# Mixer norm of the first token half: sum of squares and broadcast moved from TensorE and PSUM to VectorE transposes and DRAM round trips

A Trainium2 kernel in Tile, reviewed for correctness before it was run.

## The reference

~~~python
import jax
import jax.numpy as jnp
from jax import lax
import numpy as np
D_MODEL = 1024
BATCH = 1
SEQ = 1024
DEPTH = 1
CHUNK = 64
Q_BLOCK = 128
HEAD_DIM = 64
FOX_HEADS = 8
DSA_HEADS = 8
IDX_HEADS = 8
IDX_DIM = 32
TOPK_MAX = 256
ROPE_THETA = 500000.0
ROPE_FRACTION = 4
D_FF = 2816
N_SUBLAYERS = 3
NORM_EPS = 1e-6
FOX_WIDTH = FOX_HEADS * HEAD_DIM
DSA_WIDTH = DSA_HEADS * HEAD_DIM
IN_SIZES = (FOX_WIDTH, FOX_WIDTH, FOX_WIDTH, FOX_HEADS, DSA_WIDTH, HEAD_DIM, HEAD_DIM, IDX_HEADS * IDX_DIM, IDX_DIM, IDX_HEADS, D_MODEL, D_MODEL)
D_IN = sum(IN_SIZES)
kernel_name = 'hybrid_fox_dsa_macaron_block'
def rms_norm(x, g):
    xf = x.astype(jnp.float32)
    y = xf * lax.rsqrt(jnp.mean(xf * xf, axis=-1, keepdims=True) + NORM_EPS)
    return (y * g.astype(jnp.float32)).astype(x.dtype)
def modulate(x, g, shift, scale):
    return rms_norm(x, g) * (1 + scale[:, None, :]) + shift[:, None, :]
def swiglu(h, w1, w3, w2):
    return (jax.nn.silu(h @ w1) * (h @ w3)) @ w2
def rope_tables(positions, rot_dim):
    inv_freq = ROPE_THETA ** (-jnp.arange(0, rot_dim, 2, dtype=jnp.float32) / rot_dim)
    ang = positions.astype(jnp.float32)[..., None] * inv_freq
    return jnp.cos(ang), jnp.sin(ang)
def partial_rope(x, cos, sin):
    half = cos.shape[-1]
    x1 = x[..., :half].astype(jnp.float32)
    x2 = x[..., half:2 * half].astype(jnp.float32)
    r1 = (x1 * cos - x2 * sin).astype(x.dtype)
    r2 = (x2 * cos + x1 * sin).astype(x.dtype)
    return jnp.concatenate([r1, r2, x[..., 2 * half:]], axis=-1)
def fox_attention(q, k, v, log_f):
    B, S, H, dh = q.shape
    F = jnp.cumsum(log_f.astype(jnp.float32), axis=1).transpose(0, 2, 1)
    kpos = jnp.arange(S)
    scale = dh ** -0.5
    def block(i):
        qs = i * Q_BLOCK
        qb = lax.dynamic_slice_in_dim(q, qs, Q_BLOCK, axis=1)
        Fq = lax.dynamic_slice_in_dim(F, qs, Q_BLOCK, axis=2)
        s = jnp.einsum('bqhd,bkhd->bhqk', qb, k, preferred_element_type=jnp.float32) * scale
        s = s + Fq[..., None] - F[:, :, None, :]
        qpos = qs + jnp.arange(Q_BLOCK)
        mask = kpos[None, :] <= qpos[:, None]
        s = jnp.where(mask[None, None], s, -jnp.inf)
        p = jax.nn.softmax(s, axis=-1)
        return jnp.einsum('bhqk,bkhd->bqhd', p.astype(v.dtype), v)
    out = lax.map(block, jnp.arange(S // Q_BLOCK))
    return out.transpose(1, 0, 2, 3, 4).reshape(B, S, H, dh)
def dsa_attention(q, k, v, iq, ik, iw, top_k):
    B, S, H, dh = q.shape
    kchunk = jnp.arange(S) // CHUNK
    scale = dh ** -0.5
    idx_scale = IDX_DIM ** -0.5
    def block(i):
        qs = i * Q_BLOCK
        qb = lax.dynamic_slice_in_dim(q, qs, Q_BLOCK, axis=1)
        iqb = lax.dynamic_slice_in_dim(iq, qs, Q_BLOCK, axis=1)
        iwb = lax.dynamic_slice_in_dim(iw, qs, Q_BLOCK, axis=1)
        qchunk = (qs + jnp.arange(Q_BLOCK)) // CHUNK
        admissible = kchunk[None, :] <= qchunk[:, None]
        dots = jnp.einsum('bqhd,bkd->bqhk', iqb, ik, preferred_element_type=jnp.float32) * idx_scale
        score = jnp.einsum('bqh,bqhk->bqk', iwb.astype(jnp.float32), jax.nn.relu(dots))
        score = jnp.where(admissible[None], score, -jnp.inf)
        _, sel = lax.top_k(score, top_k)
        kg = jax.vmap(lambda kb, ib: kb[ib])(k, sel)
        vg = jax.vmap(lambda vb, ib: vb[ib])(v, sel)
        valid = (sel // CHUNK) <= qchunk[None, :, None]
        s = jnp.einsum('bqhd,bqkd->bhqk', qb, kg, preferred_element_type=jnp.float32) * scale
        s = jnp.where(valid[:, None], s, -jnp.inf)
        p = jax.nn.softmax(s, axis=-1)
        return jnp.einsum('bhqk,bqkd->bqhd', p.astype(vg.dtype), vg)
    out = lax.map(block, jnp.arange(S // Q_BLOCK))
    return out.transpose(1, 0, 2, 3, 4).reshape(B, S, H, dh)
def hybrid_mixer(h, w_in, fox_f_bias, fox_qk_g, dsa_qk_g, w_br_fox, w_br_dsa, w_out, rope_a, rope_i, top_k):
    B, S, _ = h.shape
    cos_a, sin_a = rope_a
    cos_i, sin_i = rope_i
    z = h @ w_in
    split_points = [int(p) for p in np.cumsum(IN_SIZES)[:-1]]
    (fq, fk, fv, ff, dq, dk, dv, iq, ik, iw, ga, gb) = jnp.split(z, split_points, axis=-1)
    fq = rms_norm(fq.reshape(B, S, FOX_HEADS, HEAD_DIM), fox_qk_g[0])
    fk = rms_norm(fk.reshape(B, S, FOX_HEADS, HEAD_DIM), fox_qk_g[1])
    fv = fv.reshape(B, S, FOX_HEADS, HEAD_DIM)
    log_f = jax.nn.log_sigmoid(ff.astype(jnp.float32) + fox_f_bias.astype(jnp.float32))
    ya = fox_attention(fq, fk, fv, log_f).reshape(B, S, FOX_WIDTH)
    dq = partial_rope(rms_norm(dq.reshape(B, S, DSA_HEADS, HEAD_DIM), dsa_qk_g[0]), cos_a[:, :, None, :], sin_a[:, :, None, :])
    dk = partial_rope(rms_norm(dk, dsa_qk_g[1]), cos_a, sin_a)
    iq = partial_rope(iq.reshape(B, S, IDX_HEADS, IDX_DIM), cos_i[:, :, None, :], sin_i[:, :, None, :])
    ik = partial_rope(ik, cos_i, sin_i)
    iw = iw * (IDX_HEADS ** -0.5)
    yb = dsa_attention(dq, dk, dv, iq, ik, iw, top_k).reshape(B, S, DSA_WIDTH)
    merged = jax.nn.sigmoid(ga) * (ya @ w_br_fox) + jax.nn.sigmoid(gb) * (yb @ w_br_dsa)
    return merged @ w_out
def setup_inputs(seed: int = 0) -> dict:
    key = jax.random.key(seed)
    ks = jax.random.split(key, 24)
    L = DEPTH
    def nrm(k, shape, fan_in, gain=1.0):
        return jax.random.normal(k, shape, jnp.float32) * (gain * fan_in ** -0.5)
    x = jax.random.normal(ks[0], (BATCH, SEQ, D_MODEL), jnp.float32)
    c = jax.random.normal(ks[1], (BATCH, D_MODEL), jnp.float32)
    offsets = jax.random.randint(ks[2], (BATCH, 1), 0, 1024) * CHUNK
    positions = (offsets + jnp.arange(SEQ, dtype=jnp.int32)[None, :]).astype(jnp.int32)
    ada_w = nrm(ks[3], (L, D_MODEL, 3 * N_SUBLAYERS * D_MODEL), D_MODEL, 0.5)
    ada_b = 0.02 * jax.random.normal(ks[4], (L, 3 * N_SUBLAYERS * D_MODEL), jnp.float32)
    norm_g = 1.0 + 0.05 * jax.random.normal(ks[5], (L, N_SUBLAYERS, D_MODEL), jnp.float32)
    ffn1_w1 = nrm(ks[6], (L, D_MODEL, D_FF), D_MODEL)
    ffn1_w3 = nrm(ks[7], (L, D_MODEL, D_FF), D_MODEL)
    ffn1_w2 = nrm(ks[8], (L, D_FF, D_MODEL), D_FF)
    w_in = nrm(ks[9], (L, D_MODEL, D_IN), D_MODEL)
    fox_f_bias = 2.0 + 0.1 * jax.random.normal(ks[10], (L, FOX_HEADS), jnp.float32)
    fox_qk_g = 1.0 + 0.05 * jax.random.normal(ks[11], (L, 2, HEAD_DIM), jnp.float32)
    dsa_qk_g = 1.0 + 0.05 * jax.random.normal(ks[12], (L, 2, HEAD_DIM), jnp.float32)
    w_br_fox = nrm(ks[13], (L, FOX_WIDTH, D_MODEL), FOX_WIDTH)
    w_br_dsa = nrm(ks[14], (L, DSA_WIDTH, D_MODEL), DSA_WIDTH)
    w_out = nrm(ks[15], (L, D_MODEL, D_MODEL), D_MODEL)
    ffn2_w1 = nrm(ks[16], (L, D_MODEL, D_FF), D_MODEL)
    ffn2_w3 = nrm(ks[17], (L, D_MODEL, D_FF), D_MODEL)
    ffn2_w2 = nrm(ks[18], (L, D_FF, D_MODEL), D_FF)
    return {'x': x, 'c': c, 'positions': positions, 'ada_w': ada_w, 'ada_b': ada_b,
            'norm_g': norm_g, 'ffn1_w1': ffn1_w1, 'ffn1_w3': ffn1_w3, 'ffn1_w2': ffn1_w2,
            'w_in': w_in, 'fox_f_bias': fox_f_bias, 'fox_qk_g': fox_qk_g, 'dsa_qk_g': dsa_qk_g,
            'w_br_fox': w_br_fox, 'w_br_dsa': w_br_dsa, 'w_out': w_out,
            'ffn2_w1': ffn2_w1, 'ffn2_w3': ffn2_w3, 'ffn2_w2': ffn2_w2}
def reference(x, c, positions, ada_w, ada_b, norm_g, ffn1_w1, ffn1_w3, ffn1_w2, w_in, fox_f_bias, fox_qk_g, dsa_qk_g, w_br_fox, w_br_dsa, w_out, ffn2_w1, ffn2_w3, ffn2_w2):
    B, S, _ = x.shape
    top_k = min(TOPK_MAX, S // 4)
    rope_a = rope_tables(positions, HEAD_DIM // ROPE_FRACTION)
    rope_i = rope_tables(positions, IDX_DIM // ROPE_FRACTION)
    cond = jax.nn.silu(c)
    for l in range(DEPTH):
        mod = (cond @ ada_w[l] + ada_b[l]).reshape(B, N_SUBLAYERS, 3, D_MODEL)
        h = modulate(x, norm_g[l, 0], mod[:, 0, 0], mod[:, 0, 1])
        x = x + 0.5 * mod[:, 0, 2][:, None, :] * swiglu(h, ffn1_w1[l], ffn1_w3[l], ffn1_w2[l])
        h = modulate(x, norm_g[l, 1], mod[:, 1, 0], mod[:, 1, 1])
        y = hybrid_mixer(h, w_in[l], fox_f_bias[l], fox_qk_g[l], dsa_qk_g[l], w_br_fox[l], w_br_dsa[l], w_out[l], rope_a, rope_i, top_k)
        x = x + mod[:, 1, 2][:, None, :] * y
        h = modulate(x, norm_g[l, 2], mod[:, 2, 0], mod[:, 2, 1])
        x = x + 0.5 * mod[:, 2, 2][:, None, :] * swiglu(h, ffn2_w1[l], ffn2_w3[l], ffn2_w2[l])
    return x
_drawn_inputs = setup_inputs
def setup_inputs(seed=0):
    import zlib
    import numpy as np
    out = dict(_drawn_inputs(seed))
    spreads = {}
    factors = {'ada_b': 3.705, 'norm_g': 4.454, 'fox_f_bias': 64.0, 'fox_qk_g': 8.0, 'dsa_qk_g': 8.0}
    for name, (base, spread) in spreads.items():
        noise = np.random.default_rng([zlib.crc32(name.encode()), seed]).standard_normal(out[name].shape)
        drawn = base * np.exp(spread * noise) if base else spread * noise
        out[name] = jnp.asarray(drawn.astype(out[name].dtype))
    for name, factor in factors.items():
        out[name] = (out[name] * factor).astype(out[name].dtype)
    return out
~~~

## The kernel before

This version passed the check below.

Parts that the change does not touch are left out, as marked.

~~~python
from bisect import insort
from contextlib import ExitStack
from itertools import islice
import re
import numpy as np
import concourse.bass as bass
import concourse.tile as tile
from concourse import mybir
F32 = mybir.dt.float32
F32R = mybir.dt.float32r
BF16 = mybir.dt.bfloat16
U32 = mybir.dt.uint32
I32 = mybir.dt.int32
U16 = mybir.dt.uint16
AF = mybir.ActivationFunctionType
ALU = mybir.AluOpType
AX = mybir.AxisListType
PSUM = bass.MemoryType.PSUM
DRAM = bass.MemoryType.DRAM
D = 1024
T = 1024
FF = 2816
NF = FF // 128
H = 512
EPS = 1e-6
BIG = 1e30
NEG = -3e38
TOPK = 256
INV_A = [500000.0 ** (-i / 16) for i in range(0, 16, 2)]
INV_I = [500000.0 ** (-i / 8) for i in range(0, 8, 2)]
class K:
    pass
WIDTH = {BF16: 2, U16: 2}
# ... lines 34 to 46 left out
class Pairs:
# ... lines 48 to 51 left out
    def tile(self, shape, dt, name, **_):
        if self.rest is None:
            t = self.p.tile([128, T], dt, name=name, **self.kw)
# ... lines 55 to 109 left out
class LateTile(View):
# ... lines 111 to 115 left out
    def real(self):
        if self.t is None:
# ... lines 118 to 126 left out
            self.t = self.pool.p.tile(self.full, self.dt, **kw)
        return self.t
class LatePool:
    def __init__(self, plan, p, space, own):
        self.plan, self.p, self.space, self.own = plan, p, space, own
    def tile(self, shape, dt, in_turn=False, **kw):
        t = LateTile(self, shape, dt, kw)
        t.in_turn = in_turn
# ... lines 135 to 137 left out
    def lay(self, *tags):
        for tag, n, dt, bufs in tags:
            for i in range(bufs):
                self.p.tile([128, n], dt, tag=f"{tag}{i}", name=tag, bufs=1)
# ... lines 142 to 147 left out
LOG = []
WARM, KEEP = 36, 8
HOLDS, TOP = (0.0, 0.1), 4
class Plan:
    ENGINES = ("tensor", "vector", "scalar", "gpsimd", "sync")
# ... lines 153 to 389 left out
    LEAVE = {"tensor": 0.177, "vector": 0.096, "scalar": 0.12, "gpsimd": 0.045, "sync": 0.0}
    ENTER = {"tensor": 0.044, "vector": 0.022, "scalar": 0.023, "gpsimd": 0.1, "sync": 0.016}
# ... lines 392 to 413 left out
    def replay(self, order, free, wire):
        free, end, half, port, first = dict(free), {}, False, {"vector": 0.0, "gpsimd": 0.0}, 0.0
        self.starts = starts = {}
        for _, _, t, e, _ in order:
# ... lines 418 to 423 left out
            if t.port:
                s = max(s, port["gpsimd" if e == "vector" else "vector"])
            d = self.takes(t)
            if e == "tensor":
                if t.op == "transpose" or not t.half:
                    late = s > at + 0.001
                    if half:
                        s = max(s, at + 0.093)
                        late = True
                    half = False
                    if late and t.op == "matmul":
                        d += 0.1
                    over = 0.0
                elif t.paired:
                    over = first
                else:
# ... lines 440 to 447 left out
                end[t] = s + d + over + self.LEAVE[e]
            elif e == "sync":
                wire = max(wire, s + 1.3) + t.bytes / 345e3
                end[t] = wire + 1.7
# ... lines 452 to 466 left out
    SLACK = 5.0
    def flush(self, keep=(), pulls=(), tail=0.0):
        for x in keep:
            x.tile.uses += 1
# ... lines 471 to 475 left out
        def back(st):
            for t, (t.left, t.ready) in zip(tasks, st[0]):
                t.placed = False
            for x, (x.uses, x.slot, e, w) in zip(tiles, st[1]):
                for n, v in (("end", e), ("written", w)):
# ... lines 481 to 487 left out
        def plan(exact, f, hold, due=None, late=0.0):
# ... lines 489 to 498 left out
            return [(cost, order, state(), free, self.starts, {t: t.needs for t in tasks}, f)]
        plans = plan(True, 1.0, 0.0) + plan(False, 1.0, 0.05)
        for f in pulls:
            plans += plan(True, f, 0.0)
# ... lines 503 to 530 left out
def split(k, hi, lo, src, act=True):
# ... lines 532 to 536 left out
    nc.vector.tensor_sub(lo, src, hi.bitcast(F32))
def mm3(k, out, w_hi, w_lo, m_hi, m_lo, start, stop, onto=False):
    mm = k.nc.tensor.matmul
    kw = dict(skip_group_check=True) if onto else {}
    mm(out, w_hi, m_hi, start=start and not onto, stop=False, **kw)
    mm(out, w_hi, m_lo, start=False, stop=False, **kw)
    mm(out, w_lo, m_hi, start=False, stop=stop, **kw)
def rsqrt(k, y, v, pool, tag):
    nc = k.nc
    a = pool.tile(list(v.shape), F32, tag=tag, name=tag, bufs=2)
    nc.vector.tensor_scalar(a.bitcast(U32), v.bitcast(U32), 1, None, op0=ALU.logical_shift_right)
    nc.vector.tensor_scalar(y.bitcast(U32), a.bitcast(U32), -1.0, float(0x5F3759DF), op0=ALU.mult, op1=ALU.add)
    for _ in range(3):
        nc.vector.scalar_tensor_tensor(a, y, -0.5, y, op0=ALU.mult, op1=ALU.mult)
        nc.vector.tensor_mul(a, a, v)
        nc.vector.scalar_tensor_tensor(y, a, 1.5, y, op0=ALU.add, op1=ALU.mult)
class SquareSum:
    def __init__(self, k, eng=None):
        self.k, self.acc, self.eng = k, None, eng or k.nc.gpsimd
    def add(self, x):
        nc = self.k.nc
        sq = t512(self.k, name="nsq" if self.acc else "nacc")
        nc.scalar.activation(sq, x, AF.Square)
        if self.acc:
            self.eng.tensor_add(self.acc, self.acc, sq)
        else:
            self.acc = sq
def norm_rms(k, acc, tmp, ptile, n=1):
    nc = k.nc
    ps = ptile()
    for b in range(4):
        nc.tensor.matmul(ps[:, b * n:b * n + n], acc[:, b * 128:b * 128 + 128], k.ones_col.to_broadcast([128, n]),
                         start=True, stop=True)
    return norm_root(k, ps[:, 0:4 * n:n], tmp)
def norm_root(k, t, tmp):
    v = tmp.tile([128, 4], F32, tag="nv", name="nv", bufs=2)
    k.nc.vector.tensor_scalar(v, t, 1.0 / D, EPS, op0=ALU.mult, op1=ALU.add)
    r = tmp.tile([128, 4], F32, tag="nr", name="nr", bufs=2)
    rsqrt(k, r, v, tmp, "na")
    return r
def norm_spread(k, r, ptile):
    rb = ptile()
    for b in range(4):
        k.nc.tensor.matmul(rb[:, b * 128:b * 128 + 128], r[:, b:b + 1].to_broadcast([128, 128]), k.ident,
                           start=True, stop=True)
    return rb
def norm_apply(k, s, hf, x, rb, cs=range(8)):
    nc = k.nc
    if cs[0] == 0:
        k.hh[hf], k.hl[hf] = [], []
    u = {}
    def scaled(c):
        u[c] = t512(k, name="nt")
        nc.vector.tensor_mul(u[c], x[c][hf], rb)
    scaled(cs[0])
    for c in cs:
        if c + 1 in cs:
            scaled(c + 1)
        t = u[c]
# ... lines 596 to 598 left out
        split(k, a, b, t)
        k.hh[hf].append(a)
        k.hl[hf].append(b)
class Ring:
    def __init__(self, *pools):
# ... lines 604 to 606 left out
    def raw(self):
        p, n = self.raws[self.j % len(self.raws)]
        self.j += 1
        return p.tile([128, D], F32, tag="wr", name="wr", bufs=n)
    def pair(self):
        p, n = self.split[self.i % len(self.split)]
        self.i += 1
        return tuple(p.tile([128, D], F32R, tag=t, name=t, bufs=n, in_turn=True) for t in ("wh", "wl"))
# ... lines 615 to 627 left out
def t512(k, dt=F32, name="t", home="c"):
    p, tag, n = k.homes[home]
    return p.tile([128, H], dt, tag=tag, name=name, bufs=n)
class Halves:
    def __init__(self, k, pool, halves, engines):
        self.k, self.pool, self.halves, self.engines, self.n = k, pool, halves, engines, 0
    def split(self, src):
        nc = self.k.nc
        hi, lo = (self.pool.tile([128, H], F32R, tag=t, name=t, bufs=self.halves) for t in ("wh", "wl"))
# ... lines 637 to 640 left out
    def raw(self, src, i, home="c", name="wr"):
        t = t512(self.k, name=name, home=home)
        self.k.nc.sync.dma_start(t, src[:, i * H:i * H + H])
        return t
# ... lines 645 to 649 left out
def proj_t(k, ps, w, hf):
    hi, lo = w
    for c in range(8):
        cs = slice(c * 128, c * 128 + 128)
        mm3(k, ps, hi[:, cs], lo[:, cs], k.hh[hf][c], k.hl[hf][c], c == 0, c == 7)
        yield
def load_group(k, src, n):
    w, k.early = k.early, []
    return w + [load_w(k, src[i], 2 * n) for i in range(len(w), 4)]
def proj_n(k, ps, w, n, tk):
    hf, o = tk // 4, (tk % 4) * 128
    for c in range(8):
        hi, lo = w[c // 2] if len(w) == 4 else w[c]
        j = c % 2 * n if len(w) == 4 else 0
        cs = slice(j, j + n)
        mm3(k, ps, k.hh[hf][c][:, o:o + 128], k.hl[hf][c][:, o:o + 128], hi[:, cs], lo[:, cs], c == 0, c == 7)
def chunks(w):
    return (1, w) if w <= 512 else (2, w // 2)
# ... lines 668 to 673 left out
def rope_tables(k, pos_i, room, inv_t):
# ... lines 675 to 678 left out
    nc.vector.tensor_copy(pf, pos_i)
    nc.vector.tensor_mul(ang, pf[:, :, None].to_broadcast([128, 8, 12]), inv_t[:, None, :].to_broadcast([128, 8, 12]))
    MAGIC = 12582912.0
    two_pi = 2.0 * np.pi
# ... lines 683 to 698 left out
    PI = 3.1415925
    k.sin = k.c.tile([128, 8, 12], F32, name="sin")
    k.cos = k.c.tile([128, 8, 12], F32, name="cos")
# ... lines 702 to 708 left out
def rope(k, x, nh, cs, half, tmp, eng, tks=slice(0, 8)):
# ... lines 710 to 715 left out
    t = [tmp.tile([128, na * nh * half], F32, tag=f"rp{i}", name=f"rp{i}", bufs=1)
# ... lines 717 to 723 left out
NA = 432
O_IK, O_DK, O_DV, O_IW, O_FF = 256, 288, 352, 416, 424
def head_norm(k, x, nh, sq, gain, tmp, tag, eng):
    nc = k.nc
    n = 8 * nh
    v = tmp.tile([128, n], F32, tag=tag + "v", name=tag + "v", bufs=2)
    nc.vector.tensor_reduce(v, sq, axis=AX.X, op=ALU.add)
    head_norm2(k, x, nh, v, gain, tmp, tag, eng)
def head_norm2(k, x, nh, v, gain, tmp, tag, eng):
    r = head_factor(k, 8 * nh, v, tmp, tag)
    k.nc.vector.tensor_mul(x, x, r.rearrange("p (a b) -> p a b", a=8)[:, :, :, None].to_broadcast([128, 8, nh, 64]))
    if gain is not None:
        eng.tensor_mul(x, x, gain[:, None, None, :].to_broadcast([128, 8, nh, 64]))
def head_factor(k, n, v, tmp, tag):
    k.nc.vector.tensor_scalar(v, v, 1.0 / 64, EPS, op0=ALU.mult, op1=ALU.add)
    r = tmp.tile([128, n], F32, tag=tag + "r", name=tag + "r", bufs=2)
    rsqrt(k, r, v, tmp, tag + "a")
    return r
def small_parts(k, p, tmp, ps_t):
    nc = k.nc
    na = k.na
    sm = lambda nm: tmp.tile([128, 8, 8], F32, tag="f" + nm, name="f" + nm, bufs=1)
# ... lines 746 to 748 left out
    sq = tmp.tile([128, T], F32, tag="ir", name="dksq", bufs=2)[:, 0:512]
# ... lines 750 to 772 left out
    fr = tmp.tile([128, T], F32, tag="ir", name="fr", bufs=2)[0:8, :]
# ... lines 774 to 782 left out
def index_scores(k, p, tmp, ps_t, ps2):
# ... lines 784 to 786 left out
    iw = tmp.tile([128, 8, 8], F32, name="iw", bufs=1)
    nc.vector.tensor_scalar(iw, na[:, :, O_IW:O_FF], f32(8 ** -0.5), None, op0=ALU.mult)
    iks = p.tile([128, 8, 128], F32R, name="iks")
# ... lines 790 to 794 left out
    ikt = p.tile([128, T], F32R, name="ikt")
# ... lines 796 to 800 left out
    for h0 in (0, 2, 4, 6):
        iqs = p.tile([128, 6, 2, 128], F32R, tag="iqs", name="iqs", bufs=1)
# ... lines 803 to 807 left out
        for h in range(h0, h0 + 2):
            iqt = p.tile([128, 768], F32R, tag="iqt", name="iqt", bufs=2)
# ... lines 810 to 814 left out
            for qb in range(2, 8):
# ... lines 816 to 821 left out
                r = tmp.tile([128, T], F32, tag="ir", name="ir", bufs=3)
# ... lines 823 to 832 left out
def topk(k, tmp):
    nc = k.nc
    f = lambda nm, n=3, dt=F32: tmp.tile([128, n], dt, name="tk" + nm, bufs=1)
# ... lines 836 to 841 left out
    def rounds():
        for bit in range(31, -1, -1):
            if bit < 31:
                nc.vector.scalar_tensor_tensor(cand, key, 1 << bit, m, op0=ALU.bitwise_or, op1=ALU.bitwise_xor)
            for qb in (4, 3, 2):
                j = tmp.tile([128, 640], BF16, tag="tkj", name="tkj", bufs=1)
# ... lines 848 to 861 left out
    def halves(qb):
# ... lines 863 to 865 left out
        hs[qb], ls[qb] = (tmp.tile([128, n], U16, name=f"tk{x}{qb}") for x in "hl")
        a = tmp.tile([128, T], U16, tag="tka", name="tka", bufs=1)[:, :n]
# ... lines 868 to 870 left out
    def signs(x, c):
        for qb in (7, 6, 5):
            j = tmp.tile([128, T], BF16, tag="tka", name="tks", bufs=1)[:, :(qb + 1) * 128]
# ... lines 874 to 883 left out
    def both():
# ... lines 885 to 891 left out
        for qb in (7, 6, 5):
            e = tmp.tile([128, T], U16, tag="tke", name="tke", bufs=1)[:, :(qb + 1) * 128]
# ... lines 894 to 917 left out
def masks(k, tmp, qbs, tags, n=T):
    nc = k.nc
    for qb in qbs:
        w = (qb + 1) * 128
        t, s = k.thr[:, qb - 2:qb - 1], k.s[qb]
        e, y = (tmp.tile([128, m], BF16, tag=x, name="tk" + x, bufs=1)[:, :w] for x, m in tags)
        g = tmp.tile([128, n], F32, tag="tkg", name="tkg", bufs=1)[:, :w]
        need = tmp.tile([128, 2], F32, tag="tkn", name="tkn", bufs=2)
# ... lines 926 to 963 left out
def squares(k, tmp, v, t, tk):
    sq = tmp.tile([128, 512], F32, tag="fsq", name="fsq", bufs=1)
# ... lines 966 to 968 left out
def norm_group(k, p, tmp, src, n, ptile, wide, weight=1.9):
    t = [p.tile([128, 4, n], F32, tag="qkv", name="qkv", bufs=3) for _ in range(2)]
    v = tmp.tile([128, 8, 4], F32, tag="fv", name="fv", bufs=2)
# ... lines 972 to 984 left out
    return t
def fox_group(k, p, tmp, src, pr, ptile, wide=False):
    t = yield from norm_group(k, p, tmp, src, 384, ptile, wide)
    for h in range(2):
# ... lines 989 to 1022 left out
def gates(k, ws, hf, env, fine=1):
    nc = k.nc
    for b in range(16):
# ... lines 1026 to 1032 left out
        t = env.tile()
# ... lines 1034 to 1038 left out
class GateTiles:
    def __init__(self, pool, bank):
        self.pool, self.bank = pool, bank
    def tile(self):
        return self.pool.tile([128, H], F32, tag="gt", name="gt", bufs=2)
class GateTilesOfFox(GateTiles):
    def tile(self):
        t = self.pool.tile([128, 4, 384], F32, tag="qkv", name="qkv", bufs=3)
        return t.rearrange("p a b -> p (a b)")[:, 0:H]
def v_stack(k, p, src):
    nc = k.nc
    v = p.tile([128, 8, 128], F32R, tag="vst", name="vst", bufs=3)
# ... lines 1051 to 1053 left out
def two_heads(k, p, tag, bufs, src, nh, gain, ps_t):
    nc = k.nc
    out = [p.tile([128, T], F32R, tag=tag, name="qs", bufs=bufs) for _ in range(2)]
# ... lines 1057 to 1076 left out
def att_scores(k, p, two, qbs, ps2):
# ... lines 1078 to 1105 left out
    t3 = [p.tile([128, T], F32, tag="pr", name="pr", bufs=8) for _ in range(2)] if len(qbs) == 3 else None
    for qb in qbs:
        w, j = (qb + 1) * 128, qb // 2
        n, m = chunks(w)
        if j not in two.mn:
            two.mn[j], two.pr[j] = p.tile([128, 8], F32, tag="mn", name="mn", bufs=6), [[], []]
        mn = two.mn[j]
        for h in range(2):
# ... lines 1114 to 1119 left out
            else:
                t = p.tile([128, T], F32, tag="pr", name="pr", bufs=8)
# ... lines 1122 to 1139 left out
def att_values(k, p, two, j, ps_t, ps_y):
# ... lines 1141 to 1157 left out
    for g, a in ((g, a) for g in range(j + 1) for a in range(2)):
        pr = two.done[j]
        pt = ps_t(F32)
        hi = p.tile([128, H], F32R, tag="pth", name="pth", bufs=5)
        lo = p.tile([128, H], F32R, tag="ptl", name="ptl", bufs=5)
# ... lines 1163 to 1179 left out
    t = p.tile([64, H], F32, tag="yt", name="yt", bufs=2)
# ... lines 1181 to 1190 left out
def nat(k, src):
    t = k.ap0.tile([128, 8, 128], F32, tag="nat", name="nat", bufs=2)
    k.nc.sync.dma_start(t, src.rearrange("a p n -> p a n"))
    return t
def squares32(k, src, nh):
    t = k.ap0.tile([128, T], F32, tag="nat", name="sq32", bufs=2)
# ... lines 1197 to 1200 left out
def turned_heads(k, p, tag, bufs, src, nh, gain, home):
    nc = k.nc
    out = [p.tile([128, T], F32R, tag=tag, name="qs", bufs=bufs) for _ in range(2)]
    nc.want(*out)
    own = slice(0, nh * 64)
    for hf in range(2):
        sl = slice(hf * H, hf * H + H)
        t = home.tile([128, H], F32, tag=("pth", "ptl")[hf], name="turn", bufs=5)
# ... lines 1209 to 1230 left out
def pair_heads(k, p, kind, pr, ps_t, out):
# ... lines 1232 to 1234 left out
    if kind == "fox":
# ... lines 1236 to 1240 left out
        f = [p.tile([128, T], F32, tag="f", name="f", bufs=3) for _ in range(2)]
# ... lines 1242 to 1260 left out
SEPARATE = ((((0, 1),), 0), (((2, 3),), 1), (((4,), (5,)), 2), (((6,), (7,)), 3))
TOGETHER = ((((2, 3),), 1), (((4, 0, 1),), 0), (((5,),), 2), (((6,), (7,)), 3))
# ... lines 1263 to 1282 left out
class ModHalf:
# ... lines 1284 to 1286 left out
    def load(self, upto):
        k = self.k
        for kc in range(len(self.raws), min(8, upto)):
            t = self.tile("mraw")
            k.nc.sync.dma_start(t, k.ada_w[kc * 128:kc * 128 + 128, self.i * D + self.h * H:self.i * D + self.h * H + H])
            self.raws.append(t)
    def add(self, n=1):
        k, nc = self.k, self.k.nc
        for kc in range(self.n, self.n + n):
            c = k.cond[:, kc:kc + 1]
            if kc == 0:
                self.acc = self.tile("macc")
# ... lines 1299 to 1302 left out
    def steps(self, d_row):
# ... lines 1304 to 1308 left out
        turned, part = self.tile("mh"), self.tile("mrow")
# ... lines 1310 to 1318 left out
        four = self.tile("mfour")
# ... lines 1320 to 1323 left out
        cols = k.c.tile([128, 4], F32, tag="mcol", name="mcol", bufs=2)
# ... lines 1325 to 1377 left out
PAIRS = NF // 2
NG = 6
EARLY = 2
class Operands:
# ... lines 1382 to 1408 left out
    def second(self):
        k, nc, x = self.k, self.k.nc, self.x
        d = k.c.tile([128, 4], F32, tag="dsh", name="dsh", bufs=2)
# ... lines 1412 to 1438 left out
OPERANDS = ("b11", "b21", "b22", "t1", "t2", "t3", "t4")
class UpPair:
# ... lines 1441 to 1450 left out
    def load2(self):
        for m in range(2):
            self.a21[m], self.a22[m] = (self.wq.raw(self.w13[self.i + PAIRS, :, m], h) for h in range(2))
    def sum32(self, eng):
        sub = eng.tensor_sub
        for m in range(2):
            sub(self.a21[m], self.a11[m], self.a21[m])
            self.s2[m] = t512(self.k, name="s2")
            sub(self.s2[m], self.a22[m], self.a21[m])
    def sum14(self, eng):
        for m in range(2):
            eng.tensor_add(self.a11[m], self.a11[m], self.s2[m])
# ... lines 1463 to 1465 left out
    def weight(self, src):
        return self.ahead.pop(0) if self.ahead else self.wq.split(src)
    def block(self, ps, w, b, c, onto=False):
        s = slice(c * 128, c * 128 + 128)
        mm3(self.k, ps, w[0][:, s], w[1][:, s], *self.k.B[b][c], c == 0, c == 3, onto)
    def product(self, src, b, onto=None, bank=None):
# ... lines 1472 to 1474 left out
        return ps
    def begin(self, cs):
        if self.begun is None:
            self.begun = [(self.weight(self.a11[m]), self.opening()) for m in range(2)]
# ... lines 1479 to 1489 left out
    def steps(self):
# ... lines 1491 to 1538 left out
        for m in range(2):
# ... lines 1540 to 1555 left out
            yield
def up_all(k, pairs, head, order, steps, ahead, extra, eng, again=False, every=lambda n: n % 8):
    nc = k.nc
    order = order + [(i, n) for i in range(head) for n in range(4, 14)] + [(i, n) for i in range(head, PAIRS) for n in range(14)]
# ... lines 1560 to 1588 left out
class Down:
    ORDER = (("a11", "b11", None), ("a12", "b21", "s3"), ("s2", "t2", "s2"), ("a11", "t3", "s1"), ("a22", "t4", "s4"),
             ("a21", "t1", None), ("a12", "b22", None))
    LEAD = 6
# ... lines 1593 to 1625 left out
    def add(self, i, j, d, ps):
        k, db = self.k, 4 * i + d
        t = self.x[db][j]
        k.nc.vector.scalar_tensor_tensor(t, ps, k.G[:, self.s * 8 + db:self.s * 8 + db + 1], t, op0=ALU.mult, op1=ALU.add)
    def stores(self, last=False):
        while self.late and (last or self.late[0][0] <= self.step):
            self.late.pop(0)[1]()
# ... lines 1633 to 1695 left out
class Branches:
# ... lines 1697 to 1732 left out
    def rest(self, pt1):
# ... lines 1734 to 1736 left out
        def gated(br, d, hf, w):
            ps = pt1()
            self.product(ps, w, br, hf)
            g = t512(k, name="gr")
            nc.sync.dma_start(g, k.d_gate[br * 8 + d, :, hf * H:hf * H + H])
            self.gated(g, ps)
# ... lines 1743 to 1746 left out
        for d in range(2, 2 + EARLY):
            for hf in range(2):
                t[d, hf] = t512(k, name="gr")
                nc.sync.dma_start(t[d, hf], k.d_t[d][:, hf * H:hf * H + H])
        for d in range(2 + EARLY, 8):
# ... lines 1752 to 1754 left out
            if d == 2 + EARLY:
                for hf in range(2):
                    for pr in range(4):
                        y, a, b = k.h_tile(0, F32), t512(k, F32R, "yh"), t512(k, F32R, "yl")
                        nc.sync.dma_start(y, k.d_y[1][pr][:, hf * H:hf * H + H])
                        split(k, a, b, y)
# ... lines 1761 to 1801 left out
def beside(gen, n, main, total):
    done, sum_ = 0, 0.0
    for w in main:
        sum_ += w or 0.0
        while done < n and done * total < sum_ * n:
            next(gen, None)
# ... lines 1808 to 1836 left out
def layer(tc, xT, c, pos, ada_w, ada_b, ng, inv, w13a, w2a, w_a, w_f, w_q, w_g, fb, fg, dg, wbr, wout, w13b, w2b, out):
    with ExitStack() as es:
        k = K()
        k.nc = nc = Plan(tc)
        def pool(stack, name, own=False, **kw):
            if kw.get("space") != DRAM:
                kw["reuse_waits"] = "tile"
            return LatePool(nc, stack.enter_context(tc.tile_pool(name=name, bufs=1, **kw)), kw.get("space"), own)
        k.c = pool(es, "const")
        k.c.tile([128, 16], F32, name="pad0")
        pool(es, "edge", side="right").tile([128, 24], F32, name="pad1")
        hp = [None, pool(es, "h1", True)]
        k.h_tile = lambda hf, dt=F32R: hp[hf].tile([128, H], dt, tag="h", name="h", bufs=16)
        dp = pool(es, "dram", space=DRAM)
        k.ada_w = ada_w
        cst = lambda shape, dt, nm: k.c.tile(shape, dt, name=nm)
# ... lines 1853 to 1864 left out
        k.ident_b = cst([128, 128], BF16, "ident_b")
        k.causal_b = cst([128, 128], BF16, "causal_b")
        k.mod = cst([128, 72], F32, "mod")
        k.A = cst([128, 24], F32, "A")
        k.G = cst([128, 24], F32, "G")
        k.hh, k.hl = [None] * 2, [None] * 2
        k.tails, k.now = [], 0
        k.lo_eng = nc.gpsimd
        dram = lambda shape, nm, dt=F32: dp.tile(shape, dt, name=nm)
        split_in = lambda n, m, nm: [tuple(dram([128, m], f"d_{nm}{i}{x}") for x in "hl") for i in range(n)]
        d_wg = split_in(16, D, "wg")
        d_wf = [split_in(4, 768, f"wf{i}") for i in range(4)]
        d_wq = [split_in(4, 512, f"wq{i}") for i in range(2)]
        todo = [(w[i], d[i]) for w, d in (((w_f[2], d_wf[2]), (w_g, d_wg))) for i in range(len(d))]
        d_x = dram([8, 128, T], "d_x")
        d_row = [[dram([128, 16], f"d_row{i}{h}") for h in range(2)] for i in range(9)]
        k.d_na = dram([8, 128, NA], "d_na")
        k.d_dkv = dram([8, 128, 128], "d_dkv")
        k.d_f = dram([8, T], "d_f")
        k.d_qkv = [dram([8, 128, 384], f"d_qkv{i}") for i in range(4)]
        k.d_dq = [dram([8, 128, 128], f"d_dq{i}") for i in range(4)]
        k.d_gate = dram([16, 128, T], "d_gate")
        k.d_t = {i: dram([128, T], f"d_t{i}") for i in range(2, 2 + EARLY)}
        k.d_y = [[dram([128, T], f"d_y{b}{i}") for i in range(4)] for b in range(2)]
        s1 = ExitStack()
        hp[0] = pool(s1, "h0", True, side="right")
        d_g = [dram([PAIRS, 7, 128, H], f"d_g{i}") for i in range(2)]
        w0s = ExitStack()
        with ExitStack() as ph:
            k.wq = wq = Halves(k, pool(w0s, "w0", True, side="right"), 8, [nc.vector, nc.gpsimd])
            rp = k.c
            k.homes = {"h0": (hp[0], "h", 16), "h1": (hp[1], "h", 16), "c": (pool(ph, "common0", True), "t", 52)}
            k.homes["g"] = k.homes["c"]
            pp = pool(ph, "ps1", True, space=PSUM)
            bank = lambda: pp.tile([128, H], F32, tag="b", name="b", bufs=4)
            k.seeded = lambda: pp.tile([128, H], F32, tag="s", name="bs", bufs=4, in_turn=True)
            nc.on = True
            both = in_turn(bank, k.seeded)
            x = [[t512(k, name="x") for _ in range(2)] for _ in range(8)]
            rms = [None, None]
            def load_x(t, i, j):
                nc.sync.dma_start(t, xT[i, :, j * H:j * H + H])
# ... lines 1907 to 1911 left out
            def consts():
                yield
                nc.vector.tensor_copy(k.ident_r, k.ident)
                nc.vector.tensor_copy(k.ident_b, k.ident)
                cm = t512(k, name="cm")[:, 0:128]
                nc.gpsimd.memset(cm, 0.0)
                nc.gpsimd.affine_select(cm, cm, pattern=[[-1, 128]], compare_op=ALU.is_ge, fill=BIG, base=0,
                                        channel_multiplier=1)
                nc.vector.tensor_copy(k.causal_b, cm)
# ... lines 1921 to 1925 left out
                yield
                rope_tables(k, pos_i, t512(k, name="rt"), it)
                yield
            def parts():
                for src, dst in todo:
                    n = dst[0].shape[1]
                    m = n if n <= H else n // 2
                    for c in range(0, n, m):
                        nc.behind = 200
                        t, hi, lo = (t512(k, dt, "gw")[:, :m] for dt in (F32, F32R, F32R))
                        nc.sync.dma_start(t, src[:, c:c + m])
                        nc.scalar.activation(hi, t, AF.Copy)
                        nc.gpsimd.tensor_sub(lo, t, hi.bitcast(F32))
                        nc.behind = 0
                        yield
                        nc.behind = 200
                        for d, x in zip(dst, (hi, lo)):
                            nc.sync.dma_start(d[:, c:c + m], x.bitcast(F32))
                        nc.behind = 0
                        yield
            sq1 = [SquareSum(k, nc.vector), SquareSum(k, nc.vector)]
            wa = []
            def done(t, i, j):
                sq1[j].add(t)
                return lambda: nc.sync.dma_start(d_x[i, :, j * H:j * H + H], t)
            def stats(j):
                rms[j] = norm_rms(k, sq1[j].acc, rp, k.seeded if j == 0 else bank)
            def h0(cs):
                if cs[0] == 0:
                    rms[0] = norm_spread(k, rms[0], bank)
                norm_apply(k, 1, 0, down.x, rms[0], cs)
            def load_wa(c):
                t = t512(k, name="war")[:, 0:NA]
                nc.sync.dma_start(t, w_a[c // 2][:, c % 2 * NA:c % 2 * NA + NA])
                hi, lo = (t512(k, F32R, "wa")[:, 0:NA] for _ in range(2))
                nc.scalar.activation(hi, t, AF.Copy)
                nc.gpsimd.tensor_sub(lo, t, hi.bitcast(F32))
                wa.append((hi, lo))
            down = Down(k, 0, w2a, wq, bank, d_g[0], ["h0"] * 11 + ["h1"] * 16 + ["c"] * 6 + ["h0"] * 5 + ["c"] * 6, load_x, done, nc.vector)
            rest = side_by_side(ModHalf(k, i, h).steps(d_row)
                                for i in range(2, 6) for h in range(2))
            run = lambda i: [next(pairs[i].run) for _ in range(2)]
            wq.engines = [nc.vector]
            for i in range(8):
                load_x(x[i][0], i, 0)
            k.ada_b = const_in([128, 72], "ada_b", ada_b)
            k.ng = const_in([128, 24], "ng", ng)
            on = t512(k, name="on")[:, 0:128]
            nc.gpsimd.memset(on, 1.0)
            nc.gpsimd.affine_select(k.ident, on, pattern=[[-1, 128]], compare_op=ALU.is_equal, fill=0.0, base=0,
                                    channel_multiplier=1)
            warm = t512(k, BF16, "warm")
            nc.vector.memset(warm, 1.0)
            busy = bank()
            for _ in range(WARM):
                nc.tensor.matmul(busy, warm[:, 0:128], warm, start=True, stop=True)
            sq = SquareSum(k, nc.vector)
            for i in range(8):
                sq.add(x[i][0])
            mod[0].load()
            for i in range(2):
                pairs[i].load1("c", (0,))
            rms[0] = norm_rms(k, sq.acc, rp, bank, 128)
            mod[0].add((0, 2, 4, 6, 7))
            ops.rb[0] = norm_spread(k, rms[0], bank)
            mod[0].done()
            for c in range(2):
# ... lines 1993 to 2018 left out
            for i in range(2):
                pairs[i].load1("c", (1,))
            sq = SquareSum(k, nc.vector)
            for i in range(8):
                sq.add(x[i][1])
            rms[1] = norm_rms(k, sq.acc, rp, bank)
            ops.rb[1] = norm_spread(k, rms[1], bank)
            for i in range(2):
                run(i)
# ... lines 2028 to 2037 left out
            more()
            k.fbias = const_in([128, 8], "fbias", fb[None, :].to_broadcast([128, 8]))
            k.g_dk = const_in([128, 64], "g_dk", dg[1:2, :].to_broadcast([128, 64]))
            k.g_dq = const_in([128, 64], "g_dq", dg[0:1, :].to_broadcast([128, 64]))
            g2 = const_in([128, 2], "g2", fg)
            it = const_in([128, 12], "inv", inv)
            pos_i = k.c.tile([128, 8], I32, name="pos_i")
# ... lines 2045 to 2048 left out
            for n in range(80):
                steps.setdefault(30 + 90 * n // 80, []).append(lambda: next(gw, None))
            rest = up_all(k, pairs, head, [], steps, lambda: down.loads(down.LEAD), chain(consts(), rest),
                          (nc.vector, nc.vector), True, lambda n: n % 2)
            assert next(gw, 0) == 0
            steps = {(5, 4): [lambda: stats(0)]}
            steps.update({(6, c): [lambda c=c: h0(range(c, c + 2))] for c in range(0, 8, 2)})
            steps.update({(5, c): steps.get((5, c), []) + [lambda c=c: load_wa(c - 1)] for c in range(1, 9)})
            def more_mod():
                nc.behind = 150
                next(rest, None)
                nc.behind = 0
            for q in range(4 * PAIRS):
                steps.setdefault(divmod(q, PAIRS), []).append(more_mod)
            for q in range(0, 0):
                steps.setdefault(divmod(q, PAIRS), []).append(lambda: next(gw, None))
            down.run(steps)
            assert next(rest, None) is None and next(gw, 0) == 0
            nc.flush([t for r in down.x for t in r] + [t for r in wa for t in r] + k.hh[0] + k.hl[0] + [a.acc for a in sq1])
            w0s.close()
            w1 = pool(s1, "w1", True, side="right")
            k.w = Ring((w1, 3, 1))
            down.stores(True)
            def natural(tk, ps):
                t = t512(k, name="nat")
                nc.scalar.activation(t[:, :NA], ps[:, :NA], AF.Copy)
                nc.sync.dma_start(k.d_na[tk], t[:, :NA])
            def first(tk):
                ps = bank()
                proj_n(k, ps[:, :NA], wa, NA, tk)
                natural(tk, ps)
            first(0)
            stats(1)
            rb = norm_spread(k, rms[1], bank)
            first(1)
            first(2)
            first(3)
            ps = [k.seeded() for _ in range(4)]
            for c in range(8):
                norm_apply(k, 1, 1, down.x, rb, [c])
                for b in range(4):
                    o = slice(b * 128, b * 128 + 128)
                    mm3(k, ps[b][:, :NA], k.hh[1][c][:, o], k.hl[1][c][:, o], *wa[c], c == 0, c == 7)
            nc.behind = 100
            k.early = [load_w(k, w_f[0][i], 768) for i in range(2)]
            gate0 = load_w(k, d_wg[0], D)
            nc.behind = 0
            for b in range(4):
                natural(4 + b, ps[b])
            nc.flush(k.hh[0] + k.hl[0] + k.hh[1] + k.hl[1] + [t for w in k.early + [gate0] for t in w])
            nc.on = False
        w2 = pool(es, "w2", True)
        k.w = Ring((w1, 3, 1), (w2, 2, 2))
# ... lines 2102 to 2104 left out
        k.s = {qb: sp.tile([128, (qb + 1) * 128], F32, name=f"s{qb}") for qb in range(2, 8)}
        k.mask = {qb: sp.tile([128, (qb + 1) * 128], BF16, name=f"mk{qb}") for qb in range(2)}
        for qb in range(2):
            nc.gpsimd.memset(k.mask[qb], 0.0)
            nc.gpsimd.memset(k.mask[qb][0:64, qb * 128 + 64:qb * 128 + 128], BIG)
        k.thr = sp.tile([128, 6], F32, name="thr")
        sp.tile([128, 24], F32, name="pad2")
# ... lines 2112 to 2115 left out
        with ExitStack() as ph:
            ip = pool(ph, "idx", True)
            pp = pool(ph, "ps2", True, space=PSUM)
            pj = lambda: pp.tile([128, H], F32, tag="pj", name="pj", bufs=2)
            pt = lambda dt: pp.tile([128, H], dt, tag="pt", name="pt", bufs=2)
            p2 = lambda: pp.tile([128, T], F32, tag="p2", name="p2", bufs=2)
            k.na = ip.tile([128, 8, NA], F32, name="na")
# ... lines 2123 to 2148 left out
            ws.fill(3)
            nc.flush(k.hh[0] + k.hl[0] + k.hh[1] + k.hl[1] + [t for w in ws.q for t in w])
        k.ap0 = pool(s3, "att0", True)
        with ExitStack() as ph:
            tp = pool(ph, "topk", True)
            pg = pool(ph, "ps3", True, space=PSUM)
            pj = lambda: pg.tile([128, H], F32, tag="pj", name="pj", bufs=8)
# ... lines 2156 to 2165 left out
            t = k.ap0.tile([128, 8, 128], F32, tag="nat", name="nat", bufs=2).rearrange("p a b -> p (a b)")
            k.f0 = [t[:, h * H:h * H + H] for h in range(2)]
            for h in range(2):
                nc.sync.dma_start(k.f0[h], k.d_f[h:h + 1, 0:H].to_broadcast([128, H]))
            nc.flush(k.hh[1] + k.hl[1] + k.q2 + k.k2 + [t] + [t for w in ws.q for t in w])
        ws.parts, ws.n = [(d_wg[b], D, r2) for b in range(2, 16)] + [(wbr[b][:, 0:H], H, r2) for b in range(2, 2 + EARLY)] + [(wbr[b], D, r2) for b in range(2)], 1
        fox.close()
# ... lines 2173 to 2175 left out
        p2 = lambda: pq.tile([128, T], F32, tag="p2", name="p2", bufs=2)
        with ExitStack() as ph:
# ... lines 2178 to 2181 left out
            ap.p.tile([128, 16], F32, name="pad4")
            pt = lambda dt: pq.tile([128, H], dt, tag="pj", name="pt", bufs=4)
            py = lambda: pq.tile([128, H], F32, tag="pj", name="py", bufs=4)
            def dsa():
# ... lines 2186 to 2189 left out
                for x in k.dks:
                    for hf in range(2):
                        sl = slice(hf * H, hf * H + H)
                        nc.gpsimd.tensor_scalar(x[64:128, sl], x[0:64, sl].bitcast(F32), 1.0, 1.0, op0=ALU.mult,
                                                op1=ALU.mult)
                yield from attention(k, ap, "dsa", 4, k.d_y[1], p2, pt, py)
            br = Branches(k, wbr)
            weave((chain(attention(k, ap, "fox", 4, k.d_y[0], p2, pt, py), dsa()), 300), (behind(nc, masks(k, mp, range(5, 8), (("tke", T), ("tky", T))), 600), 40), (behind(nc, chain(gates(k, ws, 1, GateTiles(ap, py)), br.first(ws, r2, py)), 200), 155))
            nc.flush(br.kept(), [0.0, 0.25, 0.5, 0.625, 0.75, 0.875, 1.125, 1.25, 1.375, 1.5, 1.75, 2.0, 2.25, 2.5, 3.0], 4.0)
        ps.close()
        s3.close()
        d_x2 = dram([8, 2, 128, H], "d_x2")
        pp = pool(es, "ps5", True, space=PSUM)
        bank = lambda: pp.tile([128, H], F32, tag="b", name="b", bufs=4)
        k.seeded = lambda: pp.tile([128, H], F32, tag="s", name="bs", bufs=4, in_turn=True)
        both = in_turn(bank, k.seeded)
        with ExitStack() as ph:
            hp[0] = pool(ph, "h0b", True)
            k.wq = wq = Halves(k, pool(ph, "w3", True, side="right"), 8, [nc.vector])
            rp = pool(ph, "rms", True, side="right")
            rp.p.tile([128, 16], F32, name="pad3")
            k.homes = {"h0": (hp[0], "h", 16), "h1": (hp[1], "h", 16), "g": (Pairs(nc, w2, (("wr", 2), ("wh", 2), ("wl", 2))), "g", 12),
# ... lines 2212 to 2300 left out
def kernel(**inputs):
# ... lines 2302 to 2305 left out
    for name, a in layout(**{n: np.asarray(v) for n, v in inputs.items()}).items():
        arrays[f"in_{name}"] = a
        args.append(nc.dram_tensor(f"in_{name}", a.shape, mybir.dt.from_np(a.dtype), kind="ExternalInput").ap())
    args.append(nc.dram_tensor("out_dram", (8, 128, T), F32, kind="ExternalOutput").ap())
# ... lines 2310 to 2315 left out
~~~

## The change

While the down projection of the first FFN still keeps TensorE busy, the RMS factor of token half 0 should no longer need matmuls or PSUM banks. The eighth square is added straight into a column-permuted tile. VectorE then transposes its 32x32 blocks and reduces over 32 partitions. A small DRAM bounce regroups the four partial sums by token, `norm_root` makes the factors, and a second bounce broadcasts them to all 128 partitions as an SBUF tile for `norm_apply`.

~~~diff
--- before.py
+++ after.py
@@ -551,17 +551,36 @@
         nc.vector.tensor_mul(a, a, v)
         nc.vector.scalar_tensor_tensor(y, a, 1.5, y, op0=ALU.add, op1=ALU.mult)
 class SquareSum:
     def __init__(self, k, eng=None):
-        self.k, self.acc, self.eng = k, None, eng or k.nc.gpsimd
-    def add(self, x):
+        self.k, self.acc, self.eng, self.n, self.turned = k, None, eng or k.nc.gpsimd, 0, None
+    def add(self, x, turn=False):
         nc = self.k.nc
         sq = t512(self.k, name="nsq" if self.acc else "nacc")
         nc.scalar.activation(sq, x, AF.Square)
-        if self.acc:
+        self.n += 1
+        if self.n == 8 and turn:
+            self.turned = t512(self.k, name="nturn")
+            v = lambda t: t.rearrange("p (c b) -> p c b", b=16)
+            self.eng.tensor_add(self.turned.rearrange("p (b c) -> p c b", c=32), v(self.acc), v(sq))
+        elif self.acc:
             self.eng.tensor_add(self.acc, self.acc, sq)
         else:
             self.acc = sq
+def norm_far(k, sq, tmp, d):
+    nc = k.nc
+    a, t = sq.acc, sq.turned
+    nc.vector.transpose(a, t)
+    nc.vector.tensor_reduce(t[:, 0:16], a.rearrange("p (b r) -> p b r", r=32), axis=AX.X, op=ALU.add)
+    nc.sync.dma_start(d[0].rearrange("g (c b) -> (g c) b", b=16), t[:, 0:16])
+    four = a[:, 0:16].rearrange("p (g j) -> p g j", g=4)
+    nc.sync.dma_start(four, d[0].rearrange("g (p j) -> p g j", j=4))
+    v = tmp.tile([128, 4], F32, tag="nv", name="nv", bufs=2)
+    nc.vector.tensor_reduce(v, a[:, 0:16].rearrange("p (g j) -> p j g", g=4), axis=AX.X, op=ALU.add)
+    r = norm_root(k, v, tmp)
+    nc.sync.dma_start(d[1].rearrange("o (p j) -> p (o j)", j=4), r)
+    nc.sync.dma_start(t, d[1].to_broadcast([128, H]))
+    return t
 def norm_rms(k, acc, tmp, ptile, n=1):
     nc = k.nc
     ps = ptile()
     for b in range(4):
@@ -1876,8 +1895,9 @@
         d_wf = [split_in(4, 768, f"wf{i}") for i in range(4)]
         d_wq = [split_in(4, 512, f"wq{i}") for i in range(2)]
         todo = [(w[i], d[i]) for w, d in (((w_f[2], d_wf[2]), (w_g, d_wg))) for i in range(len(d))]
         d_x = dram([8, 128, T], "d_x")
+        d_n = [[dram([4, H], f"d_n{i}"), dram([1, H], f"d_r{i}")] for i in range(1)]
         d_row = [[dram([128, 16], f"d_row{i}{h}") for h in range(2)] for i in range(9)]
         k.d_na = dram([8, 128, NA], "d_na")
         k.d_dkv = dram([8, 128, 128], "d_dkv")
         k.d_f = dram([8, T], "d_f")
@@ -1945,15 +1965,13 @@
                         yield
             sq1 = [SquareSum(k, nc.vector), SquareSum(k, nc.vector)]
             wa = []
             def done(t, i, j):
-                sq1[j].add(t)
+                sq1[j].add(t, j == 0)
                 return lambda: nc.sync.dma_start(d_x[i, :, j * H:j * H + H], t)
             def stats(j):
-                rms[j] = norm_rms(k, sq1[j].acc, rp, k.seeded if j == 0 else bank)
+                rms[j] = norm_rms(k, sq1[j].acc, rp, bank) if j else norm_far(k, sq1[0], rp, d_n[0])
             def h0(cs):
-                if cs[0] == 0:
-                    rms[0] = norm_spread(k, rms[0], bank)
                 norm_apply(k, 1, 0, down.x, rms[0], cs)
             def load_wa(c):
                 t = t512(k, name="war")[:, 0:NA]
                 nc.sync.dma_start(t, w_a[c // 2][:, c % 2 * NA:c % 2 * NA + NA])
@@ -2063,9 +2081,9 @@
             for q in range(0, 0):
                 steps.setdefault(divmod(q, PAIRS), []).append(lambda: next(gw, None))
             down.run(steps)
             assert next(rest, None) is None and next(gw, 0) == 0
-            nc.flush([t for r in down.x for t in r] + [t for r in wa for t in r] + k.hh[0] + k.hl[0] + [a.acc for a in sq1])
+            nc.flush([t for r in down.x for t in r] + [t for r in wa for t in r] + k.hh[0] + k.hl[0] + [sq1[1].acc])
             w0s.close()
             w1 = pool(s1, "w1", True, side="right")
             k.w = Ring((w1, 3, 1))
             down.stores(True)
~~~

## The check

The check is the build for the chip, then a run in the instruction-level simulator with its race detector on. The run must end, and the outputs must be finite and agree with the reference within bounds. The ways it can end:

A. it passes
B. a data race: two accesses to the same memory (SBUF, PSUM or DRAM) that nothing orders, a PSUM bank conflict among them
C. a semaphore race: a wait that different increments can meet, or an increment or clear that is not ordered with a wait and can change what the wait sees
D. deadlock or hang: instructions wait on each other for ever, whether the build finds the cycle, the simulator stops, or the run times out
E. NaN or inf turns up in an output or on the way
F. wrong values: finite, but they differ from the reference by more than the check allows
G. a read of memory that was never written or still holds another tile's data, or an access out of bounds
H. the build refuses the kernel: no space, an operand or instruction that the hardware rules do not allow, or a check of the builder such as low-precision accumulation
I. the chip stops the program with an error

## The review, before the run

**Index chain.** This is the riskiest arithmetic.
- The last add writes `turned[p, 32b+c]` from token `16c+b`, with c in 0..31 and b in 0..15, so all 512 columns are written.
- VectorE transposes 32x32 blocks independently (Trainium skill, "VectorE: DVE Perf Modes"). So `a[32g+c, 32b+r] = turned[32g+r, 32b+c]`.
- The reduce over `r` leaves `t[32g+c, b]`, the sum over partition group g for token `16c+b`.
- `"g (c b) -> (g c) b"` stores it at `d[0][g, 16c+b]`. The merge is legal because 32*16 = 512 is the row stride. 128*16 = 2048 elements fill the whole [4, 512] tensor.
- The read-back gives `a[p, 4g+j] = d[0][g, 4p+j]`. The `"p (g j) -> p j g"` reduce sums over g, so `v[p, j]` belongs to token `4p+j`.
- `r` goes to `d[1][0, 4p+j]`, which is 512 elements, all written. The broadcast therefore yields tokens in natural order, as `tensor_mul(u[c], x[c][hf], rb)` needs.

**Order of accesses.**
- `a` is read by the reduce before the DMA overwrites its first 16 columns.
- `t` is read by the transpose, then rewritten in 16 columns, then read by a DMA, then overwritten by the broadcast. That last write depends on the first DMA through `d[0]`, `a`, `v`, `r` and `d[1]`.
- `d[0]` and `d[1]` are tiles of the tracked DRAM pool, so each write-then-read pair gets a semaphore wait. Other DRAM tiles of this kernel already go out and come back this way.

**When it runs.** `stats(0)` stays at step (5,4). The old version already needed all eight adds for j = 0 by then, so `turned` exists. `h0` runs at (6,0) to (6,6), before the flush, so `rms[0]` need not be kept. Only `sq1[1].acc` is needed afterwards, by `stats(1)`.

**Slots.**
- The "c" home has 52 slots. `turned` adds one tile between the eighth add and `stats(0)`, while `wa` is only partly loaded.
- Afterwards `acc` is freed where it used to be held through the flush, so the late peak is unchanged.
- `nv` now has two live tiles in one call, with `bufs=2`. The new `v` and the one in `norm_root` fit. The next `nv` belongs to `stats(1)`, after the flush.

**PSUM.** The change removes one `k.seeded` tile and one `bank` tile. The four `k.seeded()` tiles made after the flush each start with `c == 0`, so a shifted rotation does not matter for them. Removing one-column `start=True` matmuls from a seeded bank cannot harm written-bits that the old version tolerated losing.

**Operands.**
- Everything is fp32, with at most three dimensions per operand.
- The strided output of the last add is an ordinary SBUF write.
- All VectorE inputs start at partition 0.
- The `[1, H]` to `[128, H]` broadcast resembles the existing `k.d_f` load.

**Numerics.** 128 fp32 partial sums are added in another order before the same `rsqrt`. The factor moves by a few ulp, so a top-k flip at a near tie is possible but unlikely to matter.

**Least trusted.** `d[1].rearrange("o (p j) -> p (o j)", j=4)` groups a size-1 dimension of stride 512 with a dimension of 4 elements that is not its neighbour. A strict grouping test would refuse it, while one that ignores size-1 dimensions accepts it. `"(o p) j"` would have avoided the question. The wrapper's own `rearrange` is not shown either. A second, smaller doubt is whether the planner handles the vector `transpose`. `ModHalf.steps`, with its `turned` tile and [128, 16] DRAM rows, appears to use the same method. The leftover `range(1)` around `d_n` looks like tuning of code that already builds.

Chances: A 74, B 3, C 1, D 4, E 1, F 4, G 2, H 10, I 1.

Forecast: A.

## The result

The version passed the check. It also gave the right result on a Trainium2 chip.

## Why

The run passed and the chip agreed, so the build accepted every new operand and the race detector found no unordered pair. What follows reads the reasons from the code. None of the slips named below was run.

**The layout.** The eighth add writes token 16c+b to column 32b+c, through `self.turned.rearrange("p (b c) -> p c b", c=32)` on the output and `b=16` views on the inputs. VectorE transposes separate 32x32 blocks, so the reduce with `r=32` sums one group of 32 partitions and leaves partition 32g+c holding tokens 16c to 16c+15.

The store `"g (c b) -> (g c) b"` puts these at row g, column 16c+b, which is token order. The reload `"g (p j) -> p g j"` gathers the four groups of tokens 4p to 4p+3 on partition p. A slip that keeps the shapes, such as the output view `"p (c b) -> p c b"` with `b=16`, would send the sums to other tokens.

**A separate output for the permuted add.** It reads `self.acc` and `sq` and writes a third tile. Written into `acc` or `sq`, a permuted output would overwrite columns still to be read.

**The DRAM bounces.** The Trainium skill, "DMA: Bandwidth & Descriptors", states that two DMAs on one queue are not ordered and that only the full completion semaphore shows that the data landed. The code needs that wait twice: between the store to `d[0]` and its reload, and between the store to `d[1]` and its broadcast.

Both are tiles made by `dram([4, H], ...)` and `dram([1, H], ...)`, so Tile records the write and the read of each and supplies the waits. A buffer outside that tracking, with both DMAs merely on `nc.sync`, would have been a race.

**Reuse of `a` and `t`.**
- The reload overwrites `a[:, 0:16]` after the reduce has read all of `a`. That is a write after a read on one tile.
- The broadcast overwrites all of `t`, whose first 16 columns the first store reads. The chain `d[0]`, `a`, `v`, `r`, `d[1]` places that store's completion earlier.

**The slots of `nv`.** `norm_far` now passes an `nv` tile to `norm_root`, which makes a second one under the same tag. In code order, the first tile's last reader is the `tensor_scalar` that first writes the second tile. With `bufs=2` both have a slot. With `bufs=1` that instruction would wait for a slot that only its own completion could free. The old code passed a PSUM view there and did not have this pair.

**Lifetime of the factor.** `norm_far` returns `t`, which the `h0` calls at (6,0) to (6,6) read in place of the old `bank` tile. The last is traced before `nc.flush`, so `t` need not be in its list. In the "c" home, `t` takes the place of `sq1[0].acc`, which the old list kept.

**PSUM.** The change only removes accesses: the four narrow `start=True` products of `norm_rms` and the four of `norm_spread`, with the VectorE reads of their outputs.

**Not settled.** The bounds are not printed, so how large a token mix-up would have been caught is unknown. Factors misplaced among tokens of similar magnitude might move the result little. The exact peak in the 52 slots cannot be counted, because much of `Down` and the planner is left out.

## On a chip

The DMA page says that queue order does not order a dependent read, so on the chip both bounces rest on the completion waits; the race detector found no pair left unordered. The printed result agrees as far as a run can: the same version gave the right result on a Trainium2 chip, though how many runs were made is not shown.

## The review in hindsight

The forecast was right. The step that decided it was the index chain, carried through to "The broadcast therefore yields tokens in natural order", together with the DRAM pairs in "each write-then-read pair gets a semaphore wait". These are two places where the new code could have given wrong values or a race.

The place named least trusted, `d[1].rearrange("o (p j) -> p (o j)", j=4)`, was accepted by the build. Ten percent on class H, which includes that refusal, was a fair reserve, because the size-1 dimension makes the grouping unusual and the rearrange code is not printed.

One argument is thinner than the rest. Under "Slots" the review says `turned` "adds one tile between the eighth add and `stats(0)`" and that the late peak is unchanged because `acc` is freed, but it does not say that `norm_far` ends with `return t`, so the same tile lives on until the `h0` call at (6,6). After `stats(0)` the count is no higher than before, because `t` replaces the formerly kept `acc`. The review gives no count against the 52 slots, and the printed lines do not allow a full one.

## What to carry to other kernels

When a cross-partition sum moves from matmuls to block transposes and DRAM bounces, write the element's index after every view and check that it ends in the order its reader expects. For each DRAM bounce, check that the store and the load go through one tracked tile, since a shared DMA queue does not order them. When a helper's argument becomes a tile under the tag the helper itself allocates, count both as live at once. When a tile is returned as the result, follow it to its last reader before counting slots.
